# A change to a kernel

A Trainium2 kernel in raw Bass. Each change is traced through the code before it is run; then its result is given, and at the end why.

## The inputs

From the reference program:

~~~python
D_MODEL = 1024
BATCH = 1
SEQ = 256
DEPTH = 1
CHUNK = 64
MIX_WIDTH = D_MODEL
CONV_WIDTH = MIX_WIDTH // 2
CONV_KSIZE = 31
RW_WIDTH = MIX_WIDTH - CONV_WIDTH
RW_HEAD_DIM = 64
RW_HEADS = RW_WIDTH // RW_HEAD_DIM
LORA_W = 64
LORA_A = 64
LORA_G = 128
RW_PROJ = 3 * RW_WIDTH + LORA_W + LORA_A + LORA_G
IN_PROJ = 2 * CONV_WIDTH + RW_PROJ
PEER_HEADS = 8
PEER_NKEYS = 128
PEER_TOPK = 16
PEER_QDIM = 256
PEER_N_EXPERTS = PEER_NKEYS * PEER_NKEYS
PEER_TOKEN_BLOCK = 128
ALPHA = (2.0 * DEPTH) ** 0.25
BETA = (8.0 * DEPTH) ** -0.25
LN_EPS = 1e-5
GN_EPS = 64e-5
MEM_LEN = 256
HEAD_DIM = 64
EPS = 1e-6
CONV_CH = D_MODEL // 4
MOBA_WIDTH = D_MODEL // 2
N_MOBA_HEADS = MOBA_WIDTH // HEAD_DIM
GLA_WIDTH = D_MODEL // 4
N_GLA_HEADS = 4
GLA_DV = GLA_WIDTH // N_GLA_HEADS
GLA_DK = GLA_DV // 2
GLA_KEY_WIDTH = N_GLA_HEADS * GLA_DK
GLA_GATE_RANK = 16
GLA_GATE_NORMALIZER = 16.0
GLA_CHUNK = 64
MOBA_BLOCK = 256
MOBA_TOPK = 3
MOBA_QCHUNK = 32
CONV_K = 3
N_XATTN_HEADS = 4
def setup_inputs(seed=0):
    out = dict(first_inputs(seed))
    for name, value in second_inputs(seed + 1).items():
        if name != "x":
            out[name + "_2"] = value
    return out
def setup_inputs(seed=0):
    import zlib
    import numpy as np
    out = dict(_drawn_inputs(seed))
    spreads = {}
    factors = {'cond_b': 3.762,
     'conv_b': 6.8,
     'conv_ln_g': 8.0,
     'conv_ln_b': 8.0,
     'rw_w2': 8.0,
     'rw_a0': 8.0,
     'rw_kk': 8.0,
     'rw_ka': 7.241,
     'rw_rk': 3.635,
     'rw_lnx_g': 8.0,
     'rw_lnx_b': 8.0,
     'sc_conv_b_2': 6.086,
     'gla_b_gate_2': 8.0,
     'gla_norm_g_2': 3.992,
     'norm_xattn_g_2': 8.0,
     'norm_mem_g_2': 7.272,
     'ffn_conv_b_2': 23.459,
     'norm_ffn_g_2': 8.0}
    for name, (base, spread) in spreads.items():
        noise = np.random.default_rng([zlib.crc32(name.encode()), seed]).standard_normal(out[name].shape)
        drawn = base * np.exp(spread * noise) if base else spread * noise
        out[name] = __import__('jax').numpy.asarray(drawn.astype(out[name].dtype))
    for name, factor in factors.items():
        out[name] = (out[name] * factor).astype(out[name].dtype)
    return out
~~~

## The kernel

This version passes the check below. Parts that the changes do not touch are left out, as marked.

~~~python
from contextlib import ExitStack
import math
import concourse.bass as bass
from concourse import mybir
F32 = mybir.dt.float32
U32 = mybir.dt.uint32
ALU = mybir.AluOpType
ACT = mybir.ActivationFunctionType
AX = mybir.AxisListType.X
P = 128
SEQ = 256
D = 1024
NT = SEQ // P
KD = D // P
CHUNK = 64
NCH = SEQ // CHUNK
CONV_W = 512
CONV_K = 31
RW_W = 512
NPAIR = RW_W // P
NHEAD = 8
HD = 64
NKEYS = 128
PEER_H = 8
TOPK = 16
ALPHA = 2.0 ** 0.25
DECAY_SCALE = math.exp(-0.5)
LN_EPS, GN_EPS, RMS_EPS = 1e-5, 64e-5, 1e-6
LOWEST = -3.0e38
FF = 2752
FF_PAIRS = -(-FF // P)
SLOTS = 4
SLOT = 4096
BANKS = 8
PARAM_LOADS = 39
HEAD_STEPS = 26
PEER = True
SECOND = True
JOBS = [(("params",), "act")]
JOBS += [(("mod", b), "dve") for b in range(4)]
JOBS += [(("x_T", t, i), "act") for t in range(NT) for i in range(2)]
# ... lines 42 to 75 left out
def norm_jobs(name):
    return [((name, t, i), "dve") for t in range(NT) for i in range(2)]
# ... lines 78 to 103 left out
COL, COLS = {}, 0
RAW_TILES = [
# ... lines 106 to 113 left out
RAW_AT = []
# ... lines 115 to 119 left out
def weight_blocks():
    blocks = [(("cond", b), ("mod", b)) for b in range(4)]
    blocks += [(("w_in", 0), ("in_conv", 1)), (("w_in", 1), ("in_conv", 3)), (("w_in", 2), ("in_rw", 1)),
               (("w_in", 3), ("in_rw", 3)), (("w_in", 4), ("in_rw", 5)), (("w_in", 5), ("in_rw", 6))]
    blocks += [(("lora",), ("lora_g", 1))]
    blocks += [(("cond", b), ("mod", b)) for b in range(4, 12)]
    blocks += [(("w_out", i), ("out1", 1, i)) for i in range(2)]
    blocks += [(("wkv",), ("mem_v",)), (("keys",), ("keys_T", 3))]
    blocks += [(("wq", i), ("query", 2 * i + 1)) for i in range(4)]
    blocks += [(("w_in_2", 0), ("proj", "cc")), (("w_in_2", 1), ("proj", "q0")), (("w_in_2", 2), ("proj", "k0")),
               (("w_in_2", 3), ("proj", "v0")), (("w_in_2", 4), ("proj", "gqk")), (("w_in_2", 5), ("proj", "go")),
               (("w_lr",), ("gate",))]
    blocks += [(("w_out_2", i), ("out2", 1, i)) for i in range(2)]
    blocks += [(("wq_2",), ("xq",)), (("wo_2",), ("out3", 1, 1))]
    blocks += [(("up", i), ("up", 2 * i + 1)) for i in range(FF_PAIRS // 2)]
    blocks += [(("down", i), None) for i in range(6)]
    return blocks
BLOCKS = weight_blocks()
if not SECOND:
    BLOCKS = BLOCKS[:27]
def block_kernel(nc, A, out):
    ctx = ExitStack()
    with ctx:
        sems, counts = {}, {}
        def sem(name):
            if name not in sems:
                sems[name] = ctx.enter_context(nc.semaphore(name))
            return sems[name]
        def sb(name, shape, dt=F32):
            return ctx.enter_context(nc.sbuf_tensor(name, shape, dt))
        PS = ctx.enter_context(nc.psum_tensor("banks", [P, BANKS, 512], F32))
# ... lines 151 to 157 left out
        def bank(*name):
            return PS[:, number[name] % BANKS, :]
        def computed(eng, *name):
            eng.wait_ge(mm_done, number[name] + 1)
        def was_emptied(eng, *name):
            by, n = turn[name]
            eng.wait_ge(emptied[by], n)
# ... lines 165 to 167 left out
        ident = sb("ident", [P, P])
        zeros = sb("zeros", [P, P])
# ... lines 170 to 174 left out
        level = sb("level", [P, 6, P])
# ... lines 176 to 185 left out
        st = sb("st", [P, 64])
        m_k = sb("mem_k", [P, 2, SEQ])
        m_v = sb("mem_v", [P, NT, SEQ])
        ARENA = 28160
        arena = sb("arena", [P, ARENA])
        def at(off, *shape):
            v = arena[:, off:off + math.prod(shape)]
            if len(shape) == 2:
                v = v.rearrange("p (a b) -> p a b", b=shape[1])
            elif len(shape) == 3:
                v = v.rearrange("p (a b c) -> p a b c", b=shape[1], c=shape[2])
            elif len(shape) == 4:
                v = v.rearrange("p (a b c d) -> p a b c d", b=shape[1], c=shape[2], d=shape[3])
            return v
# ... lines 200 to 230 left out
        h2 = at(24832, NT, D)
# ... lines 232 to 237 left out
        s12 = at(6144, NT * PEER_H + 1, 2 * NKEYS)
        u_rows = at(10496, 8, D)
        v_slots = [at(1024 * i, D) for i in range(6)] + [at(18688 + 1024 * i, D) for i in range(2)]
        diag = at(20736, 2, 8, P)
        g2b = rows[:, 5, :]
        ln2_g, ln2_b = (hT[:, 4 * i:4 * i + 4, :].rearrange("p a b -> p (a b)") for i in range(2))
        TK = 26880
# ... lines 245 to 247 left out
        SM = 22784
# ... lines 249 to 258 left out
        gz = at(SM + 256, 2, 8)
        aw = at(SM + 272, 2, 8)
        stage = at(SM + 288, 16).bitcast(U32).rearrange("p (a b) -> p a b", b=8)
        experts = at(SM + 304, (NT * PEER_H + 1) * TOPK).bitcast(U32)
        gates = at(SM + 592, (NT * PEER_H + 1) * TOPK)
# ... lines 264 to 289 left out
            def cols(w, a, b):
                return w.rearrange("(k p) n -> p k n", p=P)[:, :, a:b]
            def slot_cols(s, n):
                return ring[:, s, 0:KD * n].rearrange("p (k n) -> p k n", n=n)
# ... lines 294 to 340 left out
        def slot(*name):
            return ring[:, place[name][0], :]
        def loaded(eng, *name):
            s, n, _ = place[name]
            eng.wait_ge(slot_in[s], n)
        def own_steps(eng, own):
            last = [own, 0]
            def signal(ins, s, n=1):
                counts[id(s)] = counts.get(id(s), 0) + n
                ins.then_inc(s, n)
                last[:] = [s, counts[id(s)]]
            def step(ins):
                signal(ins, own)
            def settled():
                eng.wait_ge(last[0], last[1])
            def mark(s, n):
                last[:] = [s, n]
                counts[id(s)] = n
            return step, signal, settled, mark
        params_in, consts_ready = sem("params_in"), sem("consts_ready")
        block = ctx.enter_context(nc.Block())
        @block.sync
        def _(sp):
            for t in range(NT):
                sp.dma_start(x[:, t, :], A["x"][0, t * P:(t + 1) * P, :]).then_inc(sem(f"x_in_{t}"), 16)
            for n, (name, free_after) in enumerate(BLOCKS):
                if n >= SLOTS:
                    before = BLOCKS[n - SLOTS]
                    if before[1] is not None:
                        computed(sp, *before[1])
                    else:
                        sp.wait_ge(down_used, before[0][1] + 1)
                s, _, loads = place[name]
                for dst, src in loads:
                    sp.dma_start(dst, src).then_inc(slot_in[s], 16)
            if not SECOND:
                sp.wait_ge(sem("x_out"), 1)
                sp.dma_start(out[0].rearrange("(t p) d -> p t d", p=P), x[:, :, :]).then_inc(sem("out_done"), 16)
                sp.wait_ge(sem("out_done"), 16)
                return
            sp.wait_ge(sem("out_ready"), NT)
            sp.dma_start(out[0].rearrange("(t p) d -> p t d", p=P), fin).then_inc(sem("out_done"), 16)
            sp.wait_ge(sem("out_done"), 16)
        @block.gpsimd
        def _(pool):
            take_step, signal, settled, mark = own_steps(pool, sem("pool_steps"))
            g = nc.gpsimd
            def step(ins):
                take_step(ins)
                settled()
            for e in (3, 4):
                signal(g.memset(raw[:, e, :], 0.0), sem("raw_zero"))
                settled()
            step(g.memset(ident[:, :], 0.0))
            step(g.affine_select(out=ident[:, :], in_=ident[:, :], pattern=[[-1, P]], compare_op=ALU.not_equal, fill=1.0,
                                 base=0, channel_multiplier=1))
            step(g.memset(zeros[:, :], 0.0))
            step(g.memset(ones[:, :], 1.0))
            step(g.memset(mean_all[:, :], 1.0 / CONV_W))
# ... lines 400 to 432 left out
            for t in range(NT):
                pool.wait_ge(sem("pairs_ready"), t + 1)
                for i, b in enumerate((2, 4, 8, 16, 32)):
                    if i >= 2:
                        computed(pool, "inv_w", t, b // 4, 1)
                    elif t:
                        computed(pool, "inv_w", t - 1, 16 * 2 ** i, 1)
                    signal(g.tensor_tensor(off_t[:, i % 2, :, :], pairs[:, :, 0, :],
                                           level[:, i + 1, :].unsqueeze(1).to_broadcast([P, NHEAD, P]), ALU.mult),
                           sem("off_ready"))
            computed(pool, "y_state", 1)
            for i in range(8):
                if i >= 2:
                    computed(pool, "row", i - 2)
                for e in range(4):
                    c = 16 + 4 * i + e
                    last = g.tensor_scalar(spread[:, i % 2, e, :], ident[:, :], mod[:, c:c + 1], None, ALU.mult)
                    step(last) if e < 3 else signal(last, sem("spread_ready"))
            if PEER:
                computed(pool, "scores", 1, 3)
                for t in range(NT):
                    with pool.Fori(t * PEER_H, (t + 1) * PEER_H) as n:
                        for r in range(2):
                            pool.wait_ge(sem("experts_ready"), n + 1)
                            g.tensor_copy(stage[:, r, :], experts[:, bass.ds(n * TOPK + 8 * r, 8)]).then_inc(sem("staged"), 1)
                            pool.wait_ge(sem("staged"), n * 2 + (r + 1))
                            g.nop(nofuse=True)
                            pool.wait_ge(sem("u_free"), n * 2 + (r + 1))
                            g.nop(nofuse=True)
                            for j in range(8):
                                g.indirect_dma_start(u_rows[:, j, :], None, A["peer_u"],
                                                     bass.IndirectOffsetOnAxis(ap=stage[:, r, j:j + 1], axis=0)
                                                     ).then_inc(sem(f"u_in_{j}"), 16)
                            pool.wait_ge(sem("v_free"), n * 2 + (r + 1))
                            g.nop(nofuse=True)
                            for j in range(8):
                                g.indirect_dma_start(v_slots[j], None, A["peer_v"],
                                                     bass.IndirectOffsetOnAxis(ap=stage[:, r, j:j + 1], axis=0)
                                                     ).then_inc(sem(f"v_in_{j}"), 16)
        @block.tensor
        def _(pe):
            state_of = {"n": 0}
            def begin(*name):
                n = number[name]
                assert n == state_of["n"], (name, JOBS[state_of["n"]])
                state_of["n"] += 1
                if n >= BANKS:
                    was_emptied(pe, *JOBS[n - BANKS][0])
                return bank(*name)
            def done(ins):
                ins.then_inc(mm_done, 1)
            mm = nc.tensor.matmul
            def weights(n, *name):
                return slot(*name)[:, 0:KD * n].rearrange("p (k n) -> p k n", n=n)
            def project_T(b, w, tiles, src, width=P):
                for i, f in enumerate(tiles):
                    for k in range(KD):
                        last = mm(b[0:width, i * SEQ:(i + 1) * SEQ], w[:, k, f * P:f * P + width], src[:, k, :],
                                  start=(k == 0), stop=(k == KD - 1))
                return last
            def project(b, w, src, t, n0, n1, at_col=0):
                for k in range(w.shape[1]):
                    last = mm(b[:, at_col:at_col + n1 - n0], src[:, k, t * P:(t + 1) * P], w[:, k, n0:n1],
                              start=(k == 0), stop=(k == w.shape[1] - 1))
                return last
            def transposes(b, tiles):
                for i, v in enumerate(tiles):
                    last = nc.tensor.transpose(b[0:v.shape[1], i * P:i * P + v.shape[0]], v, ident[0:v.shape[0], 0:v.shape[0]])
                return last
# ... lines 502 to 507 left out
            def modulation(i):
                b = begin("mod", i)
                loaded(pe, "cond", i)
                w = weights(512, "cond", i)
                for f in range(4):
                    for k in range(KD):
                        last = mm(b[:, f:f + 1], w[:, k, f * P:(f + 1) * P], silu_c[:, k:k + 1],
                                  start=(k == 0), stop=(k == KD - 1))
                done(last)
# ... lines 517 to 552 left out
            def over_heads(name, w, src):
                for i in range(2):
                    b = begin(name, i)
                    done(mm(b[:, :], w[:, :], src[:, 2 * i:2 * i + 2, :].rearrange("p a b -> p (a b)"), start=True, stop=True))
# ... lines 557 to 710 left out
            for t in range(NT):
                pe.wait_ge(sem("h2_ready"), t + 1)
                for i in range(2):
                    b = begin("h2_T", t, i)
                    done(transposes(b, [h2[:, t, (4 * i + q) * P:(4 * i + q + 1) * P] for q in range(4)]))
            was_emptied(pe, "h2_T", 1, 1)
            for i in range(8):
# ... lines 718 to 721 left out
            for t in range(NT):
                for i in range(4):
                    b = begin("scores", t, i)
                    for e in range(4):
                        h, half = 2 * i + e // 2, e % 2
                        last = mm(b[:, e * P:(e + 1) * P], qT[:, 2 * h + half, t * P:(t + 1) * P],
                                  keysT[:, half * PEER_H + h, :], start=True, stop=True)
                    done(last)
            if PEER:
                was_emptied(pe, "scores", 1, 3)
                for t in range(NT):
                    acc = [begin("y2", t, i) for i in range(2)]
                    fill = level[:, 0:4, :].rearrange("p a b -> p (a b)")
                    mm(acc[0], zeros[:, :], fill, start=True, stop=False)
                    first = mm(acc[1], zeros[:, :], fill, start=True, stop=False)
                    if t == 0:
                        first.then_inc(sem("v_free"), 1)
                    with pe.Fori(t * PEER_H, (t + 1) * PEER_H) as n:
                        for r in range(2):
                            for j in range(8):
                                pe.wait_ge(sem(f"v_in_{j}"), n * 32 + 16 * (r + 1))
                                if j % 4 == 0:
                                    pe.wait_ge(sem("diag_ready"), n * 4 + (2 * r + j // 4 + 1))
                                for i in range(2):
                                    last = mm(acc[i], diag[:, r, j, :], v_slots[j][:, i * 512:(i + 1) * 512], start=False,
                                              stop=False)
                            last.then_inc(sem("v_free"), 1)
                    for i in range(2):
                        done(mm(acc[i], zeros[:, :], fill, start=False, stop=True))
            if not SECOND:
                return
            def normed(name):
                for t in range(NT):
                    pe.wait_ge(sem(name + "_ready"), t + 1)
                    for i in range(2):
                        b = begin(name, t, i)
                        done(transposes(b, [xn2[:, t, (4 * i + q) * P:(4 * i + q + 1) * P] for q in range(4)]))
                was_emptied(pe, name, 1, 1)
# ... lines 760 to 870 left out
            for kt in range(FF_PAIRS):
# ... lines 872 to 875 left out
                w = slot("down", kt // 4)[0:n, (kt % 4) * D:(kt % 4 + 1) * D]
                for (t, i), b in acc.items():
                    last = mm(b, ffT[0:n, kt, t * P:(t + 1) * P], w[:, i * 512:i * 512 + 512], start=(kt == 0),
                              stop=(kt == FF_PAIRS - 1))
# ... lines 880 to 882 left out
                    last.then_inc(down_used, 1)
        @block.scalar
        def _(act):
            step, signal, settled, mark = own_steps(act, sem("act_steps"))
            fn = nc.scalar.activation
            def empty(ins, *name):
                signal(ins, emptied["act"])
                assert (("act", counts[id(emptied["act"])]) == turn[name]), name
            def take(dst, *name):
                computed(act, *name)
                b = bank(*name)
                if len(dst.shape) == 3:
                    b = b.rearrange("p (a b) -> p a b", a=dst.shape[1])
                elif len(dst.shape) == 4:
                    b = b.rearrange("p (a b c) -> p a b c", a=dst.shape[1], b=dst.shape[2])
                empty(fn(dst, b, ACT.Copy), *name)
            n_std = {"n": 0}
            def std(t, e, scale=1.0):
                n_std["n"] += 1
                act.wait_ge(sem("var_ready"), n_std["n"])
                signal(fn(st[:, 4 + t:5 + t], st[:, 2 * t + 1:2 * t + 2], ACT.Sqrt, bias=eps[:, e:e + 1], scale=scale),
                       sem("std_ready"))
# ... lines 905 to 1038 left out
            for i in range(8):
                take(qT[:, 2 * i:2 * i + 2, :], "query", i)
            for dst, name in ((ln2_g, "ln2_g"), (ln2_b, "ln2_b")):
                act.dma_start(dst, A[name].partition_broadcast(P)).then_inc(sem("rows2_in"), 16)
            for t in range(NT):
                for i in range(4):
                    n0 = t * PEER_H + 2 * i
                    take(s12[:, n0:n0 + 2, :], "scores", t, i)
            def soft(m, n_of):
                act.wait_ge(sem("best_ready"), n_of)
                fn(gate_e, sc, ACT.Exp, bias=st[:, 50:51], accum_out=st[:, 51:52]).then_inc(sem("soft_ready"), 1)
            if PEER:
                soft(0, 1)
                for t in range(NT):
                    with act.Fori(t * PEER_H, (t + 1) * PEER_H) as n:
                        for r in range(2):
                            act.wait_ge(sem("u_free"), n * 2 + (r + 2))
                            fn(gz[:, r, :], z[:, r, :], ACT.Gelu).then_inc(sem("gelu_ready"), 1)
                            act.wait_ge(sem("weights_ready"), n * 2 + (r + 1))
                            act.nop(nofuse=True)
                            act.wait_ge(sem("v_free"), n * 2 + r)
                            for j in range(8):
                                ins = fn(diag[:, r, j, :], ident[:, :], ACT.Copy, scale=aw[:, r, j:j + 1])
                                ins.then_inc(sem("diag_ready" if j % 4 == 3 else "diag_part"), 1)
                            if r == 0:
                                soft(None, n + 2)
                    if t == 0:
                        std(0, 0)
                std(1, 0)
            if not SECOND:
                return
            act.dma_start(fin_g, A["final_norm_g_2"].partition_broadcast(P)).then_inc(sem("fin_g_in"), 16)
            for t in range(NT):
                std(t, 2, 1.0 / D)
            take(cb, "proj", "cb")
            take(cc, "proj", "cc")
            for name, dst, scale in (("q0", q2[:, 0:2, :], HD ** -0.5), ("q1", q2[:, 2:4, :], HD ** -0.5), ("k0", k2[:, 0:2, :], 1.0),
                                     ("k1", k2[:, 2:4, :], 1.0), ("v0", v2[:, :, 0:256], 1.0), ("v1", v2[:, :, 256:512], 1.0)):
                computed(act, "proj", name)
                empty(fn(dst, bank("proj", name).rearrange("p (a b) -> p a b", a=2), ACT.Copy, scale=scale), "proj", name)
            take(at(4612, 2, SEQ), "proj", "gqk")
            take(gv, "proj", "gv")
            computed(act, "proj", "go")
            empty(fn(go, bank("proj", "go").rearrange("p (a b) -> p a b", a=2), ACT.Silu), "proj", "go")
            computed(act, "proj", "lr")
            empty(fn(glr[0:16, :], bank("proj", "lr")[0:16, 0:SEQ], ACT.Copy), "proj", "lr")
            act.wait_ge(sem("gate_abs_ready"), 1)
            step(fn(g_e, g_l, ACT.Exp, scale=-1.0))
# ... lines 1087 to 1128 left out
            def ff_silu(i):
                n = min(P, FF - i * P)
                act.wait_ge(sem("ff_conv_ready"), i + 1)
                signal(fn(ff_u[0:n, i % 4, 0, :], ff_u[0:n, i % 4, 0, :], ACT.Silu), sem("ff_silu_ready"))
            for i in range(FF_PAIRS):
# ... lines 1134 to 1137 left out
                for g, name in enumerate(("ffn_a", "ffn_g")):
                    c = COL[name] + i
                    signal(fn(ff_u[0:n, i % 4, g, :], bank("up", i)[0:n, g * SEQ:(g + 1) * SEQ], ACT.Identity,
                              bias=col[0:n, c:c + 1], scale=col[0:n, c + 3 * FF_PAIRS:c + 3 * FF_PAIRS + 1]), sem("ff_tap_ready"))
                if i:
                    ff_silu(i - 1)
            ff_silu(FF_PAIRS - 1)
            for t in range(NT):
                std(t, 2, 1.0 / D)
        @block.vector
        def _(dve):
            step, signal, settled, mark = own_steps(dve, sem("dve_steps"))
            v = nc.vector
            def empty(ins, *name):
                signal(ins, emptied["dve"])
                assert (("dve", counts[id(emptied["dve"])]) == turn[name]), (name, turn[name], counts[id(emptied["dve"])])
            def col_of(name, j):
                return col[:, COL[name] + j:COL[name] + j + 1]
            n_std = {"n": 0}
            def rstd(t):
                n_std["n"] += 1
                dve.wait_ge(sem("std_ready"), n_std["n"])
                step(v.reciprocal(st[:, 6 + t:7 + t], st[:, 4 + t:5 + t]))
                settled()
            def variance(src, t):
                bn = st[:, 8 + 12 * t:20 + 12 * t].rearrange("p (a b) -> p a b", b=6)
                for i in range(2):
                    step(v.bn_stats(bn[:, i, :], src[:, i * 512:(i + 1) * 512]))
                settled()
                signal(v.bn_aggr(st[:, 2 * t:2 * t + 2], st[:, 8 + 12 * t:20 + 12 * t]), sem("var_ready"))
            def centred(dst, src, t):
                return v.tensor_scalar(dst, src, st[:, 2 * t:2 * t + 1], st[:, 6 + t:7 + t], ALU.subtract, ALU.mult)
            def mean_square(junk, src, t):
                signal(v.scalar_tensor_tensor(out=junk, in0=src, scalar=1.0, in1=src, op0=ALU.mult, op1=ALU.mult,
                                              accum_out=st[:, 2 * t + 1:2 * t + 2]), sem("var_ready"))
# ... lines 1173 to 1183 left out
            def modulation(i):
                computed(dve, "mod", i)
                c = slice(4 * i, 4 * i + 4)
                empty(v.scalar_tensor_tensor(out=mod[:, c], in0=bank("mod", i)[:, 0:4], scalar=1.0 if i // 2 in (1, 4) else 0.0,
                                             in1=col[:, COL["cond_b"] + 4 * i:COL["cond_b"] + 4 * i + 4], op0=ALU.add, op1=ALU.add),
                      "mod", i)
# ... lines 1190 to 1197 left out
            def shift(i):
                dve.wait_ge(sem("shift_kept"), i + 1)
                for e in range(2):
                    f = 2 * i + e
                    ins = v.scalar_tensor_tensor(out=rw[:, f, 1:SEQ], in0=bank("in_rw", i)[:, e * SEQ:e * SEQ + SEQ - 1],
                                                 scalar=col_of("mu_shift", f), in1=rw[:, f, 1:SEQ], op0=ALU.mult, op1=ALU.add)
                    step(ins) if e == 0 else empty(ins, "in_rw", i)
# ... lines 1205 to 1377 left out
            for t in range(NT):
                for i in range(2):
                    computed(dve, "mem_T", t, i)
                    gain = col[:, COL["norm_mem_g_2"] + 4 * i:COL["norm_mem_g_2"] + 4 * i + 4].unsqueeze(2).to_broadcast([P, 4, P])
                    empty(v.tensor_tensor(memT[:, 4 * i:4 * i + 4, t * P:(t + 1) * P],
                                          bank("mem_T", t, i).rearrange("p (a b) -> p a b", b=P), gain, ALU.mult), "mem_T", t, i)
            def pick(m, done_before):
                n = [0]
                def s(ins):
                    ins.then_inc(sem("head_steps"), 1)
                    n[0] += 1
                def w():
                    dve.wait_ge(sem("head_steps"), done_before + n[0])
                    v.nop(nofuse=True)
                s(v.tensor_copy(tk.rearrange("p a b -> p (a b)"), s12[:, bass.ds(m, 1), :].rearrange("p a b -> p (a b)")))
                w()
                for top in range(2):
                    e = slice(8 * top, 8 * top + 8)
                    for half in range(2):
                        s(v.max(best[:, half, e], tk[:, half, :]))
                    w()
                    for half in range(2):
                        s(v.max_index(best_i[:, half, e], best[:, half, e], tk[:, half, :]))
                    if top == 0:
                        w()
                        for half in range(2):
                            s(v.match_replace(tk[:, half, :], best[:, half, e], tk[:, half, :], LOWEST))
                        w()
                w()
                s(v.tensor_tensor(cand, best[:, 0, :].unsqueeze(2).to_broadcast([P, TOPK, TOPK]),
                                  best[:, 1, :].unsqueeze(1).to_broadcast([P, TOPK, TOPK]), ALU.add))
                s(v.tensor_copy(best_f, best_i))
                w()
                flat = cand.rearrange("p a b -> p (a b)")
                for top in range(2):
                    e = slice(8 * top, 8 * top + 8)
                    s(v.max(sc[:, e], flat))
                    w()
                    s(v.max_index(sc_i[:, e], sc[:, e], flat))
                    if top == 0:
                        s(v.tensor_scalar(st[:, 50:51], sc[:, 0:1], -1.0, None, ALU.mult))
                        w()
                        s(v.match_replace(flat, sc[:, e], flat, LOWEST))
                        w()
                w()
                v.tensor_scalar(half_i[:, 0, :], sc_i, 4, None, ALU.logical_shift_right).then_inc(sem("best_ready"), 1)
                s(v.tensor_scalar(half_i[:, 1, :], sc_i, TOPK - 1, None, ALU.bitwise_and))
                w()
                s(v.tensor_copy(half_f, half_i))
                w()
                s(v.tensor_tensor(hit, half_f.unsqueeze(3).to_broadcast([P, 2, TOPK, TOPK]),
                                  iota[:, :].unsqueeze(1).unsqueeze(1).to_broadcast([P, 2, TOPK, TOPK]), ALU.is_equal))
                w()
                s(v.tensor_tensor(hit, hit, best_f.unsqueeze(2).to_broadcast([P, 2, TOPK, TOPK]), ALU.mult))
                w()
                s(v.tensor_reduce(picked, hit, AX, ALU.add))
                w()
                v.scalar_tensor_tensor(out=experts[:, bass.ds(m * TOPK, TOPK)], in0=picked[:, 0, :], scalar=float(NKEYS),
                                       in1=picked[:, 1, :], op0=ALU.mult, op1=ALU.add).then_inc(sem("experts_ready"), 1)
                dve.wait_ge(sem("soft_ready"), m + 1)
                s(v.reciprocal(st[:, 51:52], st[:, 51:52]))
                w()
                s(v.tensor_scalar(gates[:, bass.ds(m * TOPK, TOPK)], gate_e, st[:, 51:52], None, ALU.mult))
                w()
                assert n[0] == HEAD_STEPS, n[0]
            if PEER:
                was_emptied(dve, "scores", 1, 3)
                signal(v.memset(s12[:, NT * PEER_H, :], 0.0), sem("u_free"))
                settled()
                pick(0, 0)
                for t in range(NT):
                    with dve.Fori(t * PEER_H, (t + 1) * PEER_H) as n:
                        for r in range(2):
                            for j in range(8):
                                dve.wait_ge(sem(f"u_in_{j}"), n * 32 + 16 * (r + 1))
                                ins = v.scalar_tensor_tensor(out=u_rows[:, j, :], in0=u_rows[:, j, :], scalar=1.0, in1=h2[:, t, :],
                                                             op0=ALU.mult, op1=ALU.mult, accum_out=z[:, r, j:j + 1])
                                ins.then_inc(sem("u_free" if j == 7 else "u_part"), 1)
                            dve.wait_ge(sem("gelu_ready"), n * 2 + (r + 1))
                            v.tensor_tensor(aw[:, r, :], gz[:, r, :], gates[:, bass.ds(n * TOPK + 8 * r, 8)], ALU.mult
                                            ).then_inc(sem("weights_ready"), 1)
                            if r == 0:
                                pick(n + 1, (n + 1) * HEAD_STEPS)
                    dve.wait_ge(sem("rows2_in"), 32)
                    for i in range(2):
                        half = slice(i * 512, i * 512 + 512)
                        computed(dve, "y2", t, i)
                        empty(v.tensor_tensor(h2[:, t, half], bank("y2", t, i), g2b[:, half], ALU.mult), "y2", t, i)
                    settled()
                    step(v.scalar_tensor_tensor(out=x[:, t, :], in0=x[:, t, :], scalar=ALPHA, in1=h2[:, t, :], op0=ALU.mult,
                                                op1=ALU.add))
                    settled()
                    variance(x[:, t, :], t)
                    rstd(t)
                    step(centred(x[:, t, :], x[:, t, :], t))
                    settled()
                    step(v.tensor_tensor(x[:, t, :], x[:, t, :], ln2_g, ALU.mult))
                    settled()
                    step(v.tensor_tensor(x[:, t, :], x[:, t, :], ln2_b, ALU.add))
                    settled()
            if not SECOND:
                signal(v.memset(st[:, 60:61], 0.0), sem("x_out"))
                return
            def rms(t):
                mean_square(xn2[:, t, :], x[:, t, :], t)
                rstd(t)
            def normed(name, gain):
                for t in range(NT):
                    rms(t)
                    signal(v.tensor_scalar(xn2[:, t, :], x[:, t, :], st[:, 6 + t:7 + t], None, ALU.mult), sem(name + "_ready"))
                for t in range(NT):
                    for i in range(2):
                        computed(dve, name, t, i)
                        g = col[:, COL[gain] + 4 * i:COL[gain] + 4 * i + 4].unsqueeze(2).to_broadcast([P, 4, P])
                        empty(v.tensor_tensor(hT[:, 4 * i:4 * i + 4, t * P:(t + 1) * P],
                                              bank(name, t, i).rearrange("p (a b) -> p a b", b=P), g, ALU.mult), name, t, i)
            def residual(name):
                for t in range(NT):
                    for i in range(2):
                        half = slice(i * 512, i * 512 + 512)
                        computed(dve, name, t, i)
                        empty(v.tensor_tensor(x[:, t, half], x[:, t, half], bank(name, t, i), ALU.add), name, t, i)
                settled()
# ... lines 1501 to 1583 left out
            def ff_gate(i):
                n = min(P, FF - i * P)
                dve.wait_ge(sem("ff_silu_ready"), i + 1)
                signal(v.tensor_tensor(ffT[0:n, i, :], ff_u[0:n, i % 4, 0, :], ff_u[0:n, i % 4, 1, :], ALU.mult), sem("ff_ready"))
# ... lines 1588 to 1612 left out
_INS = ["x", "c", "cond_w", "cond_b", "w_in", "mu_shift", "conv_w", "conv_b", "conv_ln_g", "conv_ln_b", "rw_w0", "rw_w2",
# ... lines 1614 to 1618 left out
def kernel(**inputs):
# ... lines 1620 to 1624 left out
    for name in _INS:
        a = _np.ascontiguousarray(inputs[name])
        arrays[f"in_{name}"] = a
        args[name] = nc.dram_tensor(f"in_{name}", a.shape, mybir.dt.from_np(a.dtype), kind="ExternalInput").ap()
    out = nc.dram_tensor("out", (1, SEQ, D), F32, kind="ExternalOutput").ap()
# ... lines 1630 to 1633 left out
~~~

## The check

Each version is built for the chip and then run in the instruction-level simulator with its race detector on. The run must end, and the outputs must be finite and agree with the reference within bounds. A version can fail by a data race, a semaphore race, a deadlock, NaN or inf, wrong values, a read of memory that it has not written, or a refusal by the build. The simulator fills memory that was never written with NaN and refuses most reads of bytes that still belong to an earlier tile.

## Change 1, to the kernel above

~~~diff
--- before.py
+++ after.py
@@ -34,8 +34,6 @@
 BANKS = 8
 PARAM_LOADS = 39
 HEAD_STEPS = 26
-PEER = True
-SECOND = True
 JOBS = [(("params",), "act")]
 JOBS += [(("mod", b), "dve") for b in range(4)]
 JOBS += [(("x_T", t, i), "act") for t in range(NT) for i in range(2)]
@@ -135,8 +133,6 @@
     blocks += [(("down", i), None) for i in range(6)]
     return blocks
 BLOCKS = weight_blocks()
-if not SECOND:
-    BLOCKS = BLOCKS[:27]
 def block_kernel(nc, A, out):
     ctx = ExitStack()
     with ctx:
@@ -353,10 +349,7 @@
                 signal(ins, own)
             def settled():
                 eng.wait_ge(last[0], last[1])
-            def mark(s, n):
-                last[:] = [s, n]
-                counts[id(s)] = n
-            return step, signal, settled, mark
+            return step, signal, settled
         params_in, consts_ready = sem("params_in"), sem("consts_ready")
         block = ctx.enter_context(nc.Block())
         @block.sync
@@ -373,17 +366,12 @@
                 s, _, loads = place[name]
                 for dst, src in loads:
                     sp.dma_start(dst, src).then_inc(slot_in[s], 16)
-            if not SECOND:
-                sp.wait_ge(sem("x_out"), 1)
-                sp.dma_start(out[0].rearrange("(t p) d -> p t d", p=P), x[:, :, :]).then_inc(sem("out_done"), 16)
-                sp.wait_ge(sem("out_done"), 16)
-                return
             sp.wait_ge(sem("out_ready"), NT)
             sp.dma_start(out[0].rearrange("(t p) d -> p t d", p=P), fin).then_inc(sem("out_done"), 16)
             sp.wait_ge(sem("out_done"), 16)
         @block.gpsimd
         def _(pool):
-            take_step, signal, settled, mark = own_steps(pool, sem("pool_steps"))
+            take_step, signal, settled = own_steps(pool, sem("pool_steps"))
             g = nc.gpsimd
             def step(ins):
                 take_step(ins)
@@ -448,27 +436,26 @@
                     c = 16 + 4 * i + e
                     last = g.tensor_scalar(spread[:, i % 2, e, :], ident[:, :], mod[:, c:c + 1], None, ALU.mult)
                     step(last) if e < 3 else signal(last, sem("spread_ready"))
-            if PEER:
-                computed(pool, "scores", 1, 3)
-                for t in range(NT):
-                    with pool.Fori(t * PEER_H, (t + 1) * PEER_H) as n:
-                        for r in range(2):
-                            pool.wait_ge(sem("experts_ready"), n + 1)
-                            g.tensor_copy(stage[:, r, :], experts[:, bass.ds(n * TOPK + 8 * r, 8)]).then_inc(sem("staged"), 1)
-                            pool.wait_ge(sem("staged"), n * 2 + (r + 1))
-                            g.nop(nofuse=True)
-                            pool.wait_ge(sem("u_free"), n * 2 + (r + 1))
-                            g.nop(nofuse=True)
-                            for j in range(8):
-                                g.indirect_dma_start(u_rows[:, j, :], None, A["peer_u"],
-                                                     bass.IndirectOffsetOnAxis(ap=stage[:, r, j:j + 1], axis=0)
-                                                     ).then_inc(sem(f"u_in_{j}"), 16)
-                            pool.wait_ge(sem("v_free"), n * 2 + (r + 1))
-                            g.nop(nofuse=True)
-                            for j in range(8):
-                                g.indirect_dma_start(v_slots[j], None, A["peer_v"],
-                                                     bass.IndirectOffsetOnAxis(ap=stage[:, r, j:j + 1], axis=0)
-                                                     ).then_inc(sem(f"v_in_{j}"), 16)
+            computed(pool, "scores", 1, 3)
+            for t in range(NT):
+                with pool.Fori(t * PEER_H, (t + 1) * PEER_H) as n:
+                    for r in range(2):
+                        pool.wait_ge(sem("experts_ready"), n + 1)
+                        g.tensor_copy(stage[:, r, :], experts[:, bass.ds(n * TOPK + 8 * r, 8)]).then_inc(sem("staged"), 1)
+                        pool.wait_ge(sem("staged"), n * 2 + (r + 1))
+                        g.nop(nofuse=True)
+                        pool.wait_ge(sem("u_free"), n * 2 + (r + 1))
+                        g.nop(nofuse=True)
+                        for j in range(8):
+                            g.indirect_dma_start(u_rows[:, j, :], None, A["peer_u"],
+                                                 bass.IndirectOffsetOnAxis(ap=stage[:, r, j:j + 1], axis=0)
+                                                 ).then_inc(sem(f"u_in_{j}"), 16)
+                        pool.wait_ge(sem("v_free"), n * 2 + (r + 2))
+                        g.nop(nofuse=True)
+                        for j in range(8):
+                            g.indirect_dma_start(v_slots[j], None, A["peer_v"],
+                                                 bass.IndirectOffsetOnAxis(ap=stage[:, r, j:j + 1], axis=0)
+                                                 ).then_inc(sem(f"v_in_{j}"), 16)
         @block.tensor
         def _(pe):
             state_of = {"n": 0}
@@ -727,29 +714,26 @@
                         last = mm(b[:, e * P:(e + 1) * P], qT[:, 2 * h + half, t * P:(t + 1) * P],
                                   keysT[:, half * PEER_H + h, :], start=True, stop=True)
                     done(last)
-            if PEER:
-                was_emptied(pe, "scores", 1, 3)
-                for t in range(NT):
-                    acc = [begin("y2", t, i) for i in range(2)]
-                    fill = level[:, 0:4, :].rearrange("p a b -> p (a b)")
-                    mm(acc[0], zeros[:, :], fill, start=True, stop=False)
-                    first = mm(acc[1], zeros[:, :], fill, start=True, stop=False)
-                    if t == 0:
-                        first.then_inc(sem("v_free"), 1)
-                    with pe.Fori(t * PEER_H, (t + 1) * PEER_H) as n:
-                        for r in range(2):
-                            for j in range(8):
-                                pe.wait_ge(sem(f"v_in_{j}"), n * 32 + 16 * (r + 1))
-                                if j % 4 == 0:
-                                    pe.wait_ge(sem("diag_ready"), n * 4 + (2 * r + j // 4 + 1))
-                                for i in range(2):
-                                    last = mm(acc[i], diag[:, r, j, :], v_slots[j][:, i * 512:(i + 1) * 512], start=False,
-                                              stop=False)
-                            last.then_inc(sem("v_free"), 1)
-                    for i in range(2):
-                        done(mm(acc[i], zeros[:, :], fill, start=False, stop=True))
-            if not SECOND:
-                return
+            was_emptied(pe, "scores", 1, 3)
+            for t in range(NT):
+                acc = [begin("y2", t, i) for i in range(2)]
+                fill = level[:, 0:4, :].rearrange("p a b -> p (a b)")
+                mm(acc[0], zeros[:, :], fill, start=True, stop=False)
+                first = mm(acc[1], zeros[:, :], fill, start=True, stop=False)
+                if t == 0:
+                    first.then_inc(sem("v_free"), 2)
+                with pe.Fori(t * PEER_H, (t + 1) * PEER_H) as n:
+                    for r in range(2):
+                        for j in range(8):
+                            pe.wait_ge(sem(f"v_in_{j}"), n * 32 + 16 * (r + 1))
+                            if j % 4 == 0:
+                                pe.wait_ge(sem("diag_ready"), n * 4 + (2 * r + j // 4 + 1))
+                            for i in range(2):
+                                last = mm(acc[i], diag[:, r, j, :], v_slots[j][:, i * 512:(i + 1) * 512], start=False,
+                                          stop=False)
+                        last.then_inc(sem("v_free"), 1)
+                for i in range(2):
+                    done(mm(acc[i], zeros[:, :], fill, start=False, stop=True))
             def normed(name):
                 for t in range(NT):
                     pe.wait_ge(sem(name + "_ready"), t + 1)
@@ -883,7 +867,7 @@
                     last.then_inc(down_used, 1)
         @block.scalar
         def _(act):
-            step, signal, settled, mark = own_steps(act, sem("act_steps"))
+            step, signal, settled = own_steps(act, sem("act_steps"))
             fn = nc.scalar.activation
             def empty(ins, *name):
                 signal(ins, emptied["act"])
@@ -1047,26 +1031,23 @@
             def soft(m, n_of):
                 act.wait_ge(sem("best_ready"), n_of)
                 fn(gate_e, sc, ACT.Exp, bias=st[:, 50:51], accum_out=st[:, 51:52]).then_inc(sem("soft_ready"), 1)
-            if PEER:
-                soft(0, 1)
-                for t in range(NT):
-                    with act.Fori(t * PEER_H, (t + 1) * PEER_H) as n:
-                        for r in range(2):
-                            act.wait_ge(sem("u_free"), n * 2 + (r + 2))
-                            fn(gz[:, r, :], z[:, r, :], ACT.Gelu).then_inc(sem("gelu_ready"), 1)
-                            act.wait_ge(sem("weights_ready"), n * 2 + (r + 1))
-                            act.nop(nofuse=True)
-                            act.wait_ge(sem("v_free"), n * 2 + r)
-                            for j in range(8):
-                                ins = fn(diag[:, r, j, :], ident[:, :], ACT.Copy, scale=aw[:, r, j:j + 1])
-                                ins.then_inc(sem("diag_ready" if j % 4 == 3 else "diag_part"), 1)
-                            if r == 0:
-                                soft(None, n + 2)
-                    if t == 0:
-                        std(0, 0)
-                std(1, 0)
-            if not SECOND:
-                return
+            soft(0, 1)
+            for t in range(NT):
+                with act.Fori(t * PEER_H, (t + 1) * PEER_H) as n:
+                    for r in range(2):
+                        act.wait_ge(sem("u_free"), n * 2 + (r + 2))
+                        fn(gz[:, r, :], z[:, r, :], ACT.Gelu).then_inc(sem("gelu_ready"), 1)
+                        act.wait_ge(sem("weights_ready"), n * 2 + (r + 1))
+                        act.nop(nofuse=True)
+                        act.wait_ge(sem("v_free"), n * 2 + (r + 1))
+                        for j in range(8):
+                            ins = fn(diag[:, r, j, :], ident[:, :], ACT.Copy, scale=aw[:, r, j:j + 1])
+                            ins.then_inc(sem("diag_ready" if j % 4 == 3 else "diag_part"), 1)
+                        if r == 0:
+                            soft(None, n + 2)
+                if t == 0:
+                    std(0, 0)
+            std(1, 0)
             act.dma_start(fin_g, A["final_norm_g_2"].partition_broadcast(P)).then_inc(sem("fin_g_in"), 16)
             for t in range(NT):
                 std(t, 2, 1.0 / D)
@@ -1146,7 +1127,7 @@
                 std(t, 2, 1.0 / D)
         @block.vector
         def _(dve):
-            step, signal, settled, mark = own_steps(dve, sem("dve_steps"))
+            step, signal, settled = own_steps(dve, sem("dve_steps"))
             v = nc.vector
             def empty(ins, *name):
                 signal(ins, emptied["dve"])
@@ -1440,44 +1421,40 @@
                 s(v.tensor_scalar(gates[:, bass.ds(m * TOPK, TOPK)], gate_e, st[:, 51:52], None, ALU.mult))
                 w()
                 assert n[0] == HEAD_STEPS, n[0]
-            if PEER:
-                was_emptied(dve, "scores", 1, 3)
-                signal(v.memset(s12[:, NT * PEER_H, :], 0.0), sem("u_free"))
-                settled()
-                pick(0, 0)
-                for t in range(NT):
-                    with dve.Fori(t * PEER_H, (t + 1) * PEER_H) as n:
-                        for r in range(2):
-                            for j in range(8):
-                                dve.wait_ge(sem(f"u_in_{j}"), n * 32 + 16 * (r + 1))
-                                ins = v.scalar_tensor_tensor(out=u_rows[:, j, :], in0=u_rows[:, j, :], scalar=1.0, in1=h2[:, t, :],
-                                                             op0=ALU.mult, op1=ALU.mult, accum_out=z[:, r, j:j + 1])
-                                ins.then_inc(sem("u_free" if j == 7 else "u_part"), 1)
-                            dve.wait_ge(sem("gelu_ready"), n * 2 + (r + 1))
-                            v.tensor_tensor(aw[:, r, :], gz[:, r, :], gates[:, bass.ds(n * TOPK + 8 * r, 8)], ALU.mult
-                                            ).then_inc(sem("weights_ready"), 1)
-                            if r == 0:
-                                pick(n + 1, (n + 1) * HEAD_STEPS)
-                    dve.wait_ge(sem("rows2_in"), 32)
-                    for i in range(2):
-                        half = slice(i * 512, i * 512 + 512)
-                        computed(dve, "y2", t, i)
-                        empty(v.tensor_tensor(h2[:, t, half], bank("y2", t, i), g2b[:, half], ALU.mult), "y2", t, i)
-                    settled()
-                    step(v.scalar_tensor_tensor(out=x[:, t, :], in0=x[:, t, :], scalar=ALPHA, in1=h2[:, t, :], op0=ALU.mult,
-                                                op1=ALU.add))
-                    settled()
-                    variance(x[:, t, :], t)
-                    rstd(t)
-                    step(centred(x[:, t, :], x[:, t, :], t))
-                    settled()
-                    step(v.tensor_tensor(x[:, t, :], x[:, t, :], ln2_g, ALU.mult))
-                    settled()
-                    step(v.tensor_tensor(x[:, t, :], x[:, t, :], ln2_b, ALU.add))
-                    settled()
-            if not SECOND:
-                signal(v.memset(st[:, 60:61], 0.0), sem("x_out"))
-                return
+            was_emptied(dve, "scores", 1, 3)
+            signal(v.memset(s12[:, NT * PEER_H, :], 0.0), sem("u_free"))
+            settled()
+            pick(0, 0)
+            for t in range(NT):
+                with dve.Fori(t * PEER_H, (t + 1) * PEER_H) as n:
+                    for r in range(2):
+                        for j in range(8):
+                            dve.wait_ge(sem(f"u_in_{j}"), n * 32 + 16 * (r + 1))
+                            ins = v.scalar_tensor_tensor(out=u_rows[:, j, :], in0=u_rows[:, j, :], scalar=1.0, in1=h2[:, t, :],
+                                                         op0=ALU.mult, op1=ALU.mult, accum_out=z[:, r, j:j + 1])
+                            ins.then_inc(sem("u_free" if j == 7 else "u_part"), 1)
+                        dve.wait_ge(sem("gelu_ready"), n * 2 + (r + 1))
+                        v.tensor_tensor(aw[:, r, :], gz[:, r, :], gates[:, bass.ds(n * TOPK + 8 * r, 8)], ALU.mult
+                                        ).then_inc(sem("weights_ready"), 1)
+                        if r == 0:
+                            pick(n + 1, (n + 1) * HEAD_STEPS)
+                dve.wait_ge(sem("rows2_in"), 32)
+                for i in range(2):
+                    half = slice(i * 512, i * 512 + 512)
+                    computed(dve, "y2", t, i)
+                    empty(v.tensor_tensor(h2[:, t, half], bank("y2", t, i), g2b[:, half], ALU.mult), "y2", t, i)
+                settled()
+                step(v.scalar_tensor_tensor(out=x[:, t, :], in0=x[:, t, :], scalar=ALPHA, in1=h2[:, t, :], op0=ALU.mult,
+                                            op1=ALU.add))
+                settled()
+                variance(x[:, t, :], t)
+                rstd(t)
+                step(centred(x[:, t, :], x[:, t, :], t))
+                settled()
+                step(v.tensor_tensor(x[:, t, :], x[:, t, :], ln2_g, ALU.mult))
+                settled()
+                step(v.tensor_tensor(x[:, t, :], x[:, t, :], ln2_b, ALU.add))
+                settled()
             def rms(t):
                 mean_square(xn2[:, t, :], x[:, t, :], t)
                 rstd(t)
~~~

### Trace

1. The hunks in order.
- `PEER`, `SECOND` and the `BLOCKS[:27]` cut go; `BLOCKS` is the full list, as with `SECOND = True`.
- `own_steps` drops `mark` and returns three callables; three unpackings (pool, act, dve) follow.
- sync: the `not SECOND` exit through `x_out` goes.
- pool: the `if PEER:` body is dedented; the `v_free` wait becomes `n * 2 + (r + 2)`, was `r + 1`. It guards `v_slots[0..7]`.
- tensor: dedent; `first.then_inc(sem("v_free"), 2)`, was 1; the `not SECOND` return goes.
- scalar: dedent; the `v_free` wait becomes `n * 2 + (r + 1)`, was `n * 2 + r`. It guards `diag[:, r]`.
- vector: dedent; the `not SECOND` exit with the memset of `st[:, 60:61]` goes.

2. Do the removed flags change the emitted program? Both were `True`, so each `if PEER:` body was emitted and each `if not SECOND:` body was skipped. The only wait on `x_out` and its only increment leave together, and neither was emitted before. The final store still waits on `out_ready` for `NT`. `BLOCKS` had no cut before and has none now. A use of `PEER` or `SECOND` in the omitted lines would be a NameError; none is printed, so the question stays with those lines.

3. Does `mark` have a user? The printed bodies of pool, act and dve call `step`, `signal`, `settled`, `take_step`, never `mark`. `last` and `counts` are still updated inside `signal`, so `settled` waits on the same values as before. `own_steps` is unpacked in three places and all three are changed to three names. The omitted parts of those blocks cannot be inspected for a call.

4. Was any dedented line moved into or out of a loop? In tensor, `for t` holds `acc`, the two opening matmuls, the `if t == 0` increment, the `Fori` and the two closing matmuls, as before. In scalar, `if t == 0: std(0, 0)` stays in `for t` after the `Fori`, and `std(1, 0)` stays after `for t`. In vector, the `rows2_in` wait and the layer norm stay inside `for t`, after the `Fori`. In pool, both gather loops stay inside `for r`. Nesting is kept.

5. `v_free` by hand. Let R = 2n + r be the round, with n running 0 to 7 for t = 0 and 8 to 15 for t = 1. The increments are one of 2 at the opening of t = 0, then 1 from the last matmul of each round. After k finished rounds the value is 2 + k.

Pool wants, before overwriting the v rows for round R, that rounds 0 to R-1 have been consumed.
- R = 0: waits for 2; the opening gives 2. It passes.
- R = 1: waits for 3; this comes after round 0 finishes. The old code waited for 2 with an opening of 1, the same event.
- R = 15 (n = 7, r = 1): waits for 17 = 2 + 15, so after round 14.
- R = 16 (n = 8, r = 0): waits for 18 = 2 + 16, after all of t = 0. The opening of t = 1 adds nothing, and the `Fori` index carries on at 8.
- R = 31: waits for 33 = 2 + 31; total 34 at the end.
Each wait opens exactly when the eight slots are free.

6. Does the scalar wait still protect `diag[:, r]`? The half r was last read in round R-2, so rounds 0 to R-2 must be complete, which is R-1 rounds, value 2 + R - 1 = R + 1. The new wait is `n * 2 + (r + 1)` = R + 1.
- R = 0: waits for 1, met when the opening moves the count from 0 to 2. The old wait was for 0 and needed nothing, so this is a new dependence on tensor.
- R = 1: waits for 2, met by the opening; half 1 has had no reader yet.
- R = 2: waits for 3, after round 0, the last reader of half 0.
- R = 31: waits for 32, after round 29.
The value written is protected to the same event as before, apart from the added wait at R = 0.

7. Can that added wait close a cycle? At R = 0 scalar waits for tensor's opening matmuls. Those wait for `was_emptied(pe, "scores", 1, 3)` and for `begin("y2", 0, i)`, which needs the bank of the job eight earlier. Directly before `y2` come the eight `scores` jobs (2 tiles of 4) in issue order, so the banks are theirs, and scalar empties them through `take(s12[...], "scores", t, i)` before it reaches the loop. Tensor then needs only `zeros` and `level`, made early. So the opening depends on nothing after scalar's wait. For t = 1, `y2` follows the two t = 0 jobs, hence eight back are later `scores` banks, also emptied. No cycle there.

8. Does the rest of the ring hold? Round 0: tensor waits `v_in_j` at 16 and `diag_ready` at 1, then 2. Pool gathers v after 2 on `v_free`, already given by the opening, so v arrives. Scalar writes eight `diag` blocks; two raise `diag_ready`. Tensor consumes, `v_free` goes to 3, and pool's R = 1 gather proceeds. Scalar at R = 1 needs 2, already there, so it may run ahead by one round as before. No `v_free` wait asks for a value beyond what the opening and earlier rounds supply.

9. Can different increments meet one wait on `v_free`? All come from tensor; the PSUM page of the Trainium skill says matmuls complete in program order. So the count passes 2, 3, 4 ... in one order. The jump from 0 to 2 skips 1, but the wait for 1 is a `wait_ge`, and one increment alone can meet it. The wait for 2 at pool R = 0 and scalar R = 1 is met by that same increment. No second writer exists in the printed lines.

10. Is an increment of 2 on a matmul legal? The Trainium skill's overview says compute semaphores increment by 1, beside DMA's 16. Taken as strict, `first.then_inc(sem("v_free"), 2)` could be refused by the build. The printed `signal(ins, s, n=1)` passes a general n to `then_inc`, so the author's helper contemplates other amounts, though no printed call uses one. The skill does not describe how a larger amount is refused or carried. This stays a risk, not a finding.

11. The new opening increment sits on the matmul itself, so it fires on its completion. It is on `acc[1]`; the first opening matmul into `acc[0]` completes before it, by the program order cited in step 9. Gathers write SBUF `v_slots`, which the opening matmuls do not read. The first protected access is the u and v gather over arena memory. Opening follows the `scores` drain, unchanged from before.

12. Weighing: the edits are removal of the flags and of `mark`, plus a uniform shift of `v_free` by one in its opening, pool's wait and scalar's wait. The riskiest access is the v gather into `v_slots[j]`, closed by `pool.wait_ge(sem("v_free"), n * 2 + (r + 2))` against 2 + R. Ahead of everything else a refusal of the amount 2 is conceivable, and an omitted user of a removed name next. The forecast is a pass.

Verdict before the run: it passes the check (chance of passing: 88 in 100).

### Result

The version passed the check.

## Why change 1 passed

A near version deadlocked:

~~~text
DeadlockException: Deadlock detected!
simulate(): machine quiescent with 14 timeline(s) still parked — deadlock:
  Core 0: PL waits for PE, PE waits for PL.
  The program has branches, so an instruction said to be still to come may never run.
  Core 0: PL is stuck at I-424 (EventSemaphore, just before kernel.py:456): v_free (Sem130) is 1 and must be >= 2. PE I-2374 (Matmult, kernel.py:732) would add 1, but comes 17 instructions after I-5723, where PE is stuck; 3 more instructions would add to it.
  Core 0: PE is stuck at I-5
~~~

From that version to this one:

~~~diff
--- before.py
+++ after.py
@@ -722,5 +722,5 @@
                 first = mm(acc[1], zeros[:, :], fill, start=True, stop=False)
                 if t == 0:
-                    first.then_inc(sem("v_free"), 1)
+                    first.then_inc(sem("v_free"), 2)
                 with pe.Fori(t * PEER_H, (t + 1) * PEER_H) as n:
                     for r in range(2):
~~~

The place that could most easily have broken is the first trip of the expert loop. Pool's v gather now waits with `pool.wait_ge(sem("v_free"), n * 2 + (r + 2))`, which at n = 0, r = 0 asks for 2. The only increment that can precede any round is the opening matmul's, and `first.then_inc(sem("v_free"), 2)` supplies exactly 2.

Later, after k finished rounds the count is 2 + k. Round R = 2n + r asks for R + 2, so it waits for R finished rounds, as before. Scalar's `n * 2 + (r + 1)` is shifted by the same one.

The near version kept the opening at 1. Its message says Pool is stuck because `v_free` "is 1 and must be >= 2", and that PE I-2374, which would add 1, comes after the point where PE is stuck. The message is cut off before naming PE's wait. It is likely the `v_in_` wait ahead of the round's matmuls, which only the blocked v gathers can raise.

The rule comes from the code and the message: where the first loop-carried increment can come only after the first wait has passed, the opening credit must reach that wait's value. In the printed lines, the edits around `PEER`, `SECOND` and `mark` leave the emitted program otherwise as it was. The simulator accepted an increment of 2; a chip was not run.

The trace in hindsight. The forecast was right. Step 5 decided it: opening 2, Pool's waits 2, 3, 17, 18 and 33, final count 34, all of which recount correctly.

Step 11 is false where it says "The first protected access is the u and v gather": `v_free` guards the v gather and scalar's `diag` writes, while the u gather waits on `u_free`.

Steps 2 and 3 rested on left-out lines for other users of `PEER`, `SECOND` and `mark`; the job order in step 7 is fixed by the assert in `begin` together with the printed tensor lines, where the `y2` jobs directly follow the eight `scores` jobs.

The result settles, for this build and simulator, step 10's doubt about an increment of 2, the removed names, and the feared cycle from scalar's new wait at R = 0. It settles nothing about the chip.

To carry over. When a change shifts the values of waits on a loop-carried semaphore, check that the opening increment shifts by the same amount, by comparing it with the first trip's wait before any in-loop increment can run.
